# A change to a kernel

A Trainium2 kernel in Tile. Each change is traced through the code before it is run; then its result is given, and at the end why.

## The inputs

From the reference program:

~~~python
D_MODEL = 1024
BATCH = 1
SEQ = 256
DEPTH = 2
CHUNK = 64
D_MIX = D_MODEL
GLA_HEADS = 4
GLA_WIDTH = D_MIX // 2
GLA_DV = GLA_WIDTH // GLA_HEADS
GLA_DK = GLA_DV // 2
GLA_GATE_RANK = 16
GLA_GATE_NORMALIZER = 16.0
SGU_WIDTH = D_MIX - GLA_WIDTH
SGU_GROUPS = 4
SGU_GROUP_DIM = SGU_WIDTH // SGU_GROUPS
SGU_WINDOW = 128
COL_Q = GLA_HEADS * GLA_DK
COL_K = GLA_HEADS * GLA_DK
COL_V = GLA_WIDTH
COL_R = GLA_WIDTH
COL_A = GLA_GATE_RANK
COL_SU = SGU_WIDTH
COL_SV = SGU_WIDTH
IN_COLS = COL_Q + COL_K + COL_V + COL_R + COL_A + COL_SU + COL_SV
PEER_HEADS = 8
PEER_NKEYS = 128
PEER_EXPERTS = PEER_NKEYS * PEER_NKEYS
PEER_TOPK = 16
PEER_DQ = 256
PEER_DQ_HALF = PEER_DQ // 2
PEER_HK = PEER_HEADS * PEER_TOPK
PEER_TOKEN_BLOCK = 128
LN_EPS = 1e-5
ALPHA = (2.0 * DEPTH) ** 0.25
BETA = (8.0 * DEPTH) ** -0.25
kernel_name = "hybrid_gla_gmlp_peer_deepnorm"
_drawn_inputs = setup_inputs
def setup_inputs(seed: int = 0) -> dict:
    key = jax.random.key(seed)
    ks = jax.random.split(key, 24)
    L, D = DEPTH, D_MODEL
    nrm = lambda k, shape, s: jax.random.normal(k, shape, jnp.float32) * s
    return {
        "x": nrm(ks[0], (BATCH, SEQ, D), 1.0),
        "ln_in_g": 1.0 + nrm(ks[1], (D,), 0.02),
        "ln_in_b": nrm(ks[2], (D,), 0.02),
        "w_in": nrm(ks[3], (L, D, IN_COLS), D ** -0.5),
        "w_gate_up": nrm(ks[4], (L, GLA_GATE_RANK, GLA_HEADS * GLA_DK), GLA_GATE_RANK ** -0.5),
        "b_gate": nrm(ks[5], (L, GLA_HEADS * GLA_DK), 0.1),
        "gla_norm_g": 1.0 + nrm(ks[6], (L, GLA_DV), 0.02),
        "sgu_ln_g": 1.0 + nrm(ks[7], (L, SGU_WIDTH), 0.02),
        "sgu_ln_b": nrm(ks[8], (L, SGU_WIDTH), 0.02),
        "sgu_w": nrm(ks[9], (L, SGU_GROUPS, SGU_WINDOW, SGU_WINDOW), SGU_WINDOW ** -0.5),
        "sgu_b": 1.0 + nrm(ks[10], (L, SGU_GROUPS, SGU_WINDOW), 0.02),
        "w_out": nrm(ks[11], (L, D_MIX, D), BETA * D_MIX ** -0.5),
        "ln1_g": 1.0 + nrm(ks[12], (L, D), 0.02),
        "ln1_b": nrm(ks[13], (L, D), 0.02),
        "peer_wq": nrm(ks[14], (L, D, PEER_HEADS * PEER_DQ), D ** -0.5),
        "peer_k1": nrm(ks[15], (L, PEER_NKEYS, PEER_DQ_HALF), PEER_DQ_HALF ** -0.5),
        "peer_k2": nrm(ks[16], (L, PEER_NKEYS, PEER_DQ_HALF), PEER_DQ_HALF ** -0.5),
        "peer_u": nrm(ks[17], (L, PEER_EXPERTS, D), D ** -0.5),
        "peer_v": nrm(ks[18], (L, PEER_EXPERTS, D), BETA * PEER_HEADS ** -0.5),
        "ln2_g": 1.0 + nrm(ks[19], (L, D), 0.02),
        "ln2_b": nrm(ks[20], (L, D), 0.02),
    }
def setup_inputs(seed=0):
    import zlib
    import numpy as np
    out = dict(_drawn_inputs(seed))
    spreads = {}
    factors = {'b_gate': 4.451,
     'gla_norm_g': 7.632,
     'sgu_ln_g': 7.729,
     'sgu_ln_b': 21.806,
     'sgu_b': 7.116}
    for name, (base, spread) in spreads.items():
        noise = np.random.default_rng([zlib.crc32(name.encode()), seed]).standard_normal(out[name].shape)
        drawn = base * np.exp(spread * noise) if base else spread * noise
        out[name] = __import__('jax').numpy.asarray(drawn.astype(out[name].dtype))
    for name, factor in factors.items():
        out[name] = (out[name] * factor).astype(out[name].dtype)
    return out
~~~

## The kernel

This version passes the check below. Parts that the changes do not touch are left out, as marked.

~~~python
from contextlib import ExitStack
import numpy as np
import concourse.bass as bass
import concourse.tile as tile
from concourse import mybir
F32 = mybir.dt.float32
F32R = mybir.dt.float32r
F16 = mybir.dt.float16
U32 = mybir.dt.uint32
I32 = mybir.dt.int32
AF = mybir.ActivationFunctionType
OP = mybir.AluOpType
# ... lines 13 to 16 left out
T = 256
D = 1024
NB = 2
DC = 8
H = 4
ALPHA = (2.0 * L) ** 0.25
EPS = 1e-5
NK = 128
PH = 8
TK = 16
RECTS = [(0, 1, 16), (1, 1, 8), (2, 2, 5), (4, 4, 3), (8, 8, 1)]
NCAND = sum(na * nb for _, na, nb in RECTS)
NEG = -3.0e38
GS = 2.0 ** 15
RAW, HI, LO = 4, 3, 2
# ... lines 32 to 38 stand in the diff
class Trunk:
    def __init__(self, ctx, tc, a, dbg=None):
        self.tc, self.nc, self.a = tc, tc.nc, a
        self.dbg = dbg or {}
        nc = self.nc
        self.cp = ctx.enter_context(tc.tile_pool(name="const", bufs=1))
        self.hp = ctx.enter_context(tc.tile_pool(name="hres", bufs=1))
        self.ring = ctx.enter_context(tc.tile_pool(name="ring", bufs=2))
        self.sm = ctx.enter_context(tc.tile_pool(name="small", bufs=4))
        self.ps = ctx.enter_context(tc.tile_pool(name="ps", bufs=4, space=PSUM))
        cp = self.cp
        self.h = self.hp.tile([128, NB, D], F32, name="h")
        for b in range(NB):
            nc.sync.dma_start(self.h[:, b], a["x"][b * 128:(b + 1) * 128, :])
        self.ident = cp.tile([128, 128], F32, name="ident")
        nc.sync.dma_start(self.ident, a["ident"])
        self.iota = cp.tile([128, 128], F32, name="iota")
# ... lines 56 to 63 stand in the diff
    def raw(self):
        r = self.ring.tile([128, 1024], F32, name="raw", tag="raw", bufs=RAW)
        return r
    def load(self, src):
        raw = self.raw()
        self.nc.sync.dma_start(raw, src)
        return raw
    def split_hi(self, raw):
        hi = self.ring.tile([128, 1024], F32R, name="whi", tag="whi", bufs=HI)
        self.nc.scalar.copy(hi, raw)
        return hi
    def split_lo(self, raw, hi):
        lo = self.ring.tile([128, 1024], F32R, name="wlo", tag="wlo", bufs=LO)
        self.nc.vector.tensor_tensor(lo, raw, hi.bitcast(F32), op=OP.subtract)
        return lo
    def chunk(self, src, keep=None):
        raw = self.load(src)
        if keep is None:
            hi = self.split_hi(raw)
            return hi, self.split_lo(raw, hi)
        pool, n = keep
        hi = pool.tile([128, 1024], F32R, name="khi", tag="khi", bufs=n)
        self.nc.scalar.copy(hi, raw)
        lo = pool.tile([128, 1024], F32R, name="klo", tag="klo", bufs=n)
        self.nc.vector.tensor_tensor(lo, raw, hi.bitcast(F32), op=OP.subtract)
        return hi, lo
    def mm(self, out, pairs, start, stop):
        n = len(pairs)
        for i, (l, r) in enumerate(pairs):
            self.nc.tensor.matmul(out, lhsT=l, rhs=r, start=start and i == 0, stop=stop and i == n - 1)
    def rsqrt(self, out, var, scale=1.0):
        nc = self.nc
        n = var.shape[-1]
        t = self.sm.tile([128, 8], F32, name="rs")
        nc.vector.tensor_scalar(t[:, :n], var, scale, EPS, op0=OP.mult, op1=OP.add)
        nc.gpsimd.tensor_tensor(out, t[:, :n], self.mhalf[:, :n], op=OP.pow)
    def norm_stats(self, y):
        nc = self.nc
        k = y.shape[-1] // 512
# ... lines 103 to 110 left out
    def layer_norm(self, y, g, b):
        nc = self.nc
        mv, rs = self.norm_stats(y)
        nc.vector.scalar_tensor_tensor(y, y, mv[:, 0:1], g, op0=OP.subtract, op1=OP.mult)
        nc.vector.scalar_tensor_tensor(y, y, rs, b, op0=OP.mult, op1=OP.add)
    def load_vec(self, vec, pool):
        r = pool.tile([128, D], F32, name="vec", tag="vec", bufs=2)
        self.nc.sync.dma_start(r, vec.to_broadcast([128, D]))
        return r
    def transpose_quarter(self, src, b, q, xh, xl, later=None):
        nc = self.nc
        p = self.bank("b")
        for i in range(4):
            dc = q * 4 + i
            nc.tensor.transpose(p[:, i * 128:(i + 1) * 128], src[:, b, dc * 128:(dc + 1) * 128], self.ident)
        pv = p.rearrange("p (c t) -> p c t", c=4)
        hi = xh[:, q * 4:q * 4 + 4, b * 128:(b + 1) * 128]
        lo = xl[:, q * 4:q * 4 + 4, b * 128:(b + 1) * 128]
        nc.scalar.copy(hi, pv)
        def low():
            nc.vector.tensor_tensor(lo, pv, hi.bitcast(F32), op=OP.subtract)
        if later is None:
            low()
        else:
            later.append(low)
    def norm_sub(self, b, nm, g):
        for hf in range(2):
            w = slice(hf * 512, (hf + 1) * 512)
            y = self.h[:, b, w]
            self.nc.vector.scalar_tensor_tensor(y, y, nm, g[:, w], op0=OP.add, op1=OP.mult)
    def norm_scale(self, b, hf, rs, be, out, later):
        nc = self.nc
        w = slice(hf * 512, (hf + 1) * 512)
        y = self.h[:, b, w]
        nc.vector.scalar_tensor_tensor(y, y, rs, be[:, w], op0=OP.mult, op1=OP.add)
        if out is None:
            self.transpose_quarter(self.h, b, hf, self.xh, self.xl, later)
        else:
            nc.sync.dma_start(out[b * 128:(b + 1) * 128, w], y)
    def feature_hi(self, out, hi, ts=slice(0, T)):
        for x in (self.xh, self.xl):
            for dc in range(DC):
                self.mm(out[:, ts], [(hi[:, dc * 128:(dc + 1) * 128], x[:, dc, ts])], x is self.xh and dc == 0, False)
# ... lines 154 to 159 stand in the diff
    def token_part(self, bank, b, ch, c0=0):
        ts = slice(b * 128, (b + 1) * 128)
        for k, (hi, lo) in enumerate(ch):
            ds = [((c0 + k) * 2 + i, slice(i * 512, (i + 1) * 512)) for i in range(2)]
            for dc, w in ds:
                self.mm(bank, [(self.xh[:, dc, ts], hi[:, w]), (self.xl[:, dc, ts], hi[:, w])], dc == 0, False)
            for dc, w in ds:
                self.mm(bank, [(self.xh[:, dc, ts], lo[:, w])], False, dc == DC - 1)
    def token_mm(self, c0, l):
        banks = [self.bank("a") for _ in range(NB)]
        for c in range(0, 4, 2):
# ... lines 171 to 174 left out
    def sv_begin(self, l, keep):
        ch = [self.chunk(self.a["wmix"][l, C_SV + k], None if k < 2 else keep) for k in range(4)]
        banks = []
        def block():
            banks.append(self.bank("a"))
            self.token_part(banks[-1], len(banks) - 1, ch)
        return banks, block
    def rows_mm(self, banks, pieces, n):
        for b in range(NB):
            x = slice(b * 128, (b + 1) * 128)
            for hfs in ((0,), (1,)) if b == NB - 1 and len(pieces) > 1 else ((0, 1),):
                for at, xh, xl, hi, lo in pieces:
                    for hf in hfs:
                        f = slice(hf * 512, (hf + 1) * 512)
                        self.mm(banks[b][hf], [(xh[:, x], hi[:, f]), (xl[:, x], hi[:, f])], at == 0, False)
                    for hf in hfs:
                        f = slice(hf * 512, (hf + 1) * 512)
                        self.mm(banks[b][hf], [(xh[:, x], lo[:, f])], False, at == n - 1)
# ... lines 193 to 204 left out
    def bn_norm(self, b, st, g, be, out=None):
# ... lines 206 to 210 left out
        nc.vector.tensor_scalar(t, mv[:, 1:2], EPS, None, op0=OP.add)
        nc.vector.tensor_scalar(nm, mv[:, 0:1], -1.0, None, op0=OP.mult)
# ... lines 213 to 219 left out
    def output_norm(self, banks, g, be, out):
        nc = self.nc
        for b in range(NB):
            st = self.sm.tile([128, 2, 6], F32, name="bnst")
            for hf in range(2):
                hs = self.h[:, b, hf * 512:(hf + 1) * 512]
                nc.vector.scalar_tensor_tensor(hs, hs, ALPHA, banks[b][hf], op0=OP.mult, op1=OP.add)
                nc.vector.bn_stats(st[:, hf], hs)
            self.bn_norm(b, st, g, be, out)
    def residual_norm(self, banks, g, be, between):
        nc, sm = self.nc, self.sm
        for b in range(NB):
            s = sm.tile([128, 2], F32, name="rsum")
            for hf in range(2):
                hs = self.h[:, b, hf * 512:(hf + 1) * 512]
                nc.vector.scalar_tensor_tensor(hs, hs, ALPHA, banks[b][hf], op0=OP.mult, op1=OP.add,
                                               accum_out=s[:, hf:hf + 1])
            m = sm.tile([128, 2], F32, name="rnm")
            nc.vector.tensor_scalar(m[:, 1:2], s[:, 0:1], s[:, 1:2], -1.0 / (32 * D), op0=OP.add, op1=OP.mult)
            nc.vector.tensor_scalar(m[:, 0:1], s[:, 0:1], s[:, 1:2], -1.0 / D, op0=OP.add, op1=OP.mult)
            v = sm.tile([128, 2], F32, name="rvar")
            for hf in range(2):
                junk = self.bank("b")
                nc.scalar.activation(junk, self.h[:, b, hf * 512:(hf + 1) * 512], AF.Square, bias=m[:, 1:2],
                                     scale=1.0 / 32, accum_out=v[:, hf:hf + 1])
            def var():
                t = sm.tile([128, 1], F32, name="rve")
                nc.vector.tensor_scalar(t, v[:, 0:1], v[:, 1:2], EPS, op0=OP.add, op1=OP.add)
# ... lines 248 to 254 left out
    def mixer(self, l, banks):
        nc, a, sm = self.nc, self.a, self.sm
        with self.tc.tile_pool(name=f"mix{l}", bufs=1) as mp:
            vn = mp.tile([128, NB, 512], F32, name="vn")
            for b in range(NB):
                nc.scalar.activation(vn[:, b], banks[b], AF.Gelu)
# ... lines 261 to 263 left out
            nc.gpsimd.dma_start(cM, a["gm"])
            aT = mp.tile([17, T], F32, name="aT")
            nc.gpsimd.memset(aT, 1.0)
            hi, lo = self.chunk(a["wmix"][l, C_A])
            p = self.bank("a")
            self.feature_mm(p[:, :T], hi, lo)
            nc.scalar.copy(aT[0:16], p[0:16, :T])
            lgh = mp.tile([128, NB, T], F32R, name="lgh")
            lgl = mp.tile([128, NB, T], F32R, name="lgl")
            z = self.bank("b")
# ... lines 274 to 281 left out
            nc.vector.scalar_tensor_tensor(lg, z, 0.0, ab, op0=OP.min, op1=OP.subtract)
            self.dump("d_lg", lg)
            lgv = lg.rearrange("p (b c) -> p b c", b=NB)
            nc.scalar.copy(lgh, lgv)
            nc.vector.tensor_tensor(lgl, lgv, lgh.bitcast(F32), op=OP.subtract)
            kT = mp.tile([128, 2, T], F32, name="kT")
            qm = mp.tile([128, 2, 2, T], F32, name="qm")
            nc.gpsimd.memset(qm, 0.0)
            def project(c0, hp):
                hi, lo = self.chunk(a["wmix"][l, c0 + hp])
                p = self.bank("a")
# ... lines 293 to 303 left out
            for hp in range(2):
                cs = slice(hp * 128, (hp + 1) * 128)
                for b in range(NB):
                    for q in range(2):
                        e = self.bank("b")
                        m = cM[:, b + q * 4:b + q * 4 + 4].rearrange("p a b -> p (a b)")
                        self.mm(e, [(lgh[:, b, cs], m), (lgl[:, b, cs], m)], True, True)
                        nc.scalar.activation(dd[:, hp, b, q * 4:q * 4 + 4], e.rearrange("p (a b) -> p a b", b=128),
# ... lines 312 to 314 left out
            nc.sync.dma_start(msk, a["gmask"])
            lng = mp.tile([128, 512], F32, name="lng")
            nc.sync.dma_start(lng, a["sgu_ln_g"][l:l + 1].to_broadcast([128, 512]))
            lnb = mp.tile([128, 512], F32, name="lnb")
            nc.sync.dma_start(lnb, a["sgu_ln_b"][l:l + 1].to_broadcast([128, 512]))
# ... lines 320 to 325 left out
            nc.sync.dma_start(gg, a["gla_g"][l:l + 1].to_broadcast([128, 128]))
            late = lambda w, lv: w.rearrange("p (n e c) -> p n e c", e=2, c=1 << lv)[:, :, 1]
            both = lambda w: w.unsqueeze(1).to_broadcast([w.shape[0], 2, *w.shape[1:]])
# ... lines 329 to 331 left out
            for hp in range(2):
                for b in range(NB):
                    n = 8 - b
                    kb = kT[:, hp, b * 128:(b + 1) * 128].unsqueeze(1).to_broadcast([128, n, 128])
                    nc.gpsimd.tensor_tensor(kk[:, hp, b, :n], dd[:, hp, b, :n], kb, op=OP.mult)
                for b in range(NB):
                    ts = slice(b * 128, (b + 1) * 128)
                    for lv in range(7):
                        d = late(dd[:, hp, b, lv + 1 - b], lv)
                        nc.vector.tensor_tensor(qq[:, hp, b, lv].rearrange("p x (n c) -> p x n c", c=1 << lv), both(d),
                                                qm[:, hp, :, ts].rearrange("p x (n e c) -> p x n e c", e=2,
                                                                           c=1 << lv)[:, :, :, 1], op=OP.mult)
                nc.vector.tensor_tensor(qx[:, hp], both(dd[:, hp, 1, 7]), qm[:, hp, :, 128:256], op=OP.mult)
            at = mp.tile([128, H, 3, 128], F32, name="at")
            for hp in range(2):
                hs = slice(hp * 2, hp * 2 + 2)
                pd = self.bank("b")
                for b in range(NB):
                    ts = slice(b * 128, (b + 1) * 128)
                    nc.tensor.matmul(pd[:, b * 256:(b + 1) * 256], lhsT=kT[:, hp, ts], rhs=qm[:, hp, :, ts],
                                     start=True, stop=True)
                for b in range(NB):
                    p = [self.bank("b") for _ in range(2)]
                    pl = [p[lv // 4][:, (lv % 4) * 128:(lv % 4 + 1) * 128] for lv in range(7)]
                    for lv in range(7):
                        nc.tensor.matmul(pl[lv], lhsT=kk[:, hp, b, lv + 1 - b], rhs=qq[:, hp, b, lv],
                                         start=True, stop=True)
                    d = at[:, hs, b]
                    nc.vector.tensor_tensor(d, pd[:, b * 256:(b + 1) * 256].rearrange("p (x t) -> p x t", x=2),
                                            both(self.ident), op=OP.mult)
                    for lv in range(5):
                        c = 1 << lv
                        nc.vector.copy_predicated(
                            d.rearrange("p x (n e c) -> p x n e c", e=2, c=c)[:, :, :, 1],
                            both(late(msk[:, lv].bitcast(U32), lv)), pl[lv].rearrange("p (x n c) -> p x n c", x=2, c=c))
                    half = [v.rearrange("p (x t) -> p x t", x=2) for v in pl]
                    for r in (0, 64):
                        nc.scalar.copy(d[r:r + 32, :, r + 32:r + 64], half[5][r:r + 32, :, r // 2:r // 2 + 32])
                    nc.scalar.copy(d[0:64, :, 64:128], half[6][0:64])
                p = self.bank("b")
                nc.tensor.matmul(p[:, :256], lhsT=kk[:, hp, 0, 0], rhs=qx[:, hp], start=True, stop=True)
                nc.scalar.copy(at[:, hs, 2], p[:, :256].rearrange("p (x t) -> p x t", x=2))
            self.dump("d_at", at)
# ... lines 375 to 378 left out
            for b in range(NB):
                nc.scalar.copy(vv[:, b], banks[b])
# ... lines 381 to 384 left out
            for b in range(NB):
                nc.scalar.activation(sr[:, b], banks[b], AF.Silu)
                nc.vector.tensor_tensor(sr[:, b].rearrange("p (h c) -> p h c", h=H),
                                        sr[:, b].rearrange("p (h c) -> p h c", h=H),
                                        gg.unsqueeze(1).to_broadcast([128, H, 128]), op=OP.mult)
            for b in range(NB):
                p = self.bank("b")
                for h in range(H):
                    hs = slice(h * 128, (h + 1) * 128)
                    pr = [(at[:, h, b], vv[:, b, hs])]
                    if b == 1:
                        pr.append((at[:, h, 2], vv[:, 0, hs]))
                    self.mm(p[:, hs], pr, True, True)
                sq = mp.tile([128, 128], F32, name="sq")
                ms = sm.tile([128, 4], F32, name="ms")
                for h in range(H):
                    hs = slice(h * 128, (h + 1) * 128)
                    nc.scalar.activation(sq, p[:, hs], AF.Square, accum_out=ms[:, h:h + 1])
                ri = sm.tile([128, 4], F32, name="ri")
                self.rsqrt(ri, ms, 1.0 / 128)
                for h in range(H):
                    hs = slice(h * 128, (h + 1) * 128)
                    nc.vector.scalar_tensor_tensor(cat[:, b, hs], p[:, hs], ri[:, h:h + 1], sr[:, b, hs],
                                                   op0=OP.mult, op1=OP.mult)
            chl = mp.tile([128, 2, DC, T], F32R, name="chl", tag="m1")
# ... lines 410 to 413 left out
            for b in range(NB):
                nc.scalar.activation(uu[:, b], banks[b], AF.Gelu)
            for b in range(NB):
                p = self.bank("b")
                for g in range(4):
                    gs = slice(g * 128, (g + 1) * 128)
                    nc.tensor.matmul(p[:, gs], lhsT=sw[:, g], rhs=vn[:, b, gs], start=True, stop=True)
                for g in range(4):
                    gs = slice(g * 128, (g + 1) * 128)
                    nc.vector.scalar_tensor_tensor(cat[:, b, 512 + g * 128:640 + g * 128], p[:, gs], sb[:, g:g + 1],
                                                   uu[:, b, gs], op0=OP.add, op1=OP.mult)
            for b in range(NB):
                self.transpose_quarter(cat, b, 1, ch, cl)
            banks = [[self.bank("a") for _ in range(2)] for _ in range(NB)]
            for ds in (range(DC - MKEEP), range(DC - MKEEP, DC)):
                keep = (mp, MKEEP) if ds.stop == DC else None
                if keep:
                    g = self.load_vec(a["ln1_g"][l:l + 1], mp)
                    b_ = self.load_vec(a["ln1_b"][l:l + 1], mp)
                self.rows_mm(banks, [(dc, ch[:, dc], cl[:, dc], *self.chunk(a["wmix"][l, C_OUT + dc], keep))
                                     for dc in ds], DC)
            raws = [self.load(a["wmix"][l, C_WQ + c]) for c in range(EARLY)]
            his = [self.split_hi(r) for r in raws]
            los = [self.split_lo(r, hi) for r, hi in zip(raws, his)]
# ... lines 438 to 446 stand in the diff
        nc, a, sm = self.nc, self.a, self.sm
        with self.tc.tile_pool(name=f"peer{l}", bufs=1) as pp:
            wpool = self.tc.tile_pool(name=f"w{l}", bufs=1)
            kt = pp.tile([128, 2, 128], F32, name="kt")
            nc.sync.dma_start(kt, a["kT"][l])
            sel = pp.tile([128, T // 4, 3, 4, 2], F16, name="sel")
            g1 = pp.tile([128, T], F32, name="g1")
            g16 = pp.tile([128, T], F16, name="g16")
            scr = {}
            W = wpool.__enter__().tile([128, SPLIT, T], F32, name="W")
            W2 = pp.tile([128, 128 - SPLIT, T], F32, name="W2")
            off = [(SPLIT - 44) * T]
            def rows(j0, j1, ts=slice(0, T)):
                assert j1 <= SPLIT or j0 >= SPLIT
                return W[:, j0:j1, ts] if j1 <= SPLIT else W2[:, j0 - SPLIT:j1 - SPLIT, ts]
            def cut(j0, j1):
                return [(x, y) for x, y in ((j0, min(j1, SPLIT)), (max(j0, SPLIT), j1)) if x < y]
            def scratch(name, shape, dt=F32):
                n = int(np.prod(shape[1:]))
                v = W.rearrange("p j t -> p (j t)")[:, off[0]:off[0] + n]
                off[0] += n
                assert off[0] <= SPLIT * T
                if dt is not F32:
                    v = v.bitcast(dt)
                names = "abcde"[:len(shape) - 1]
                v = v.rearrange("p (%s) -> p %s" % (" ".join(names), " ".join(names)),
                                **{c: s for c, s in zip(names, shape[1:])})
                scr[name] = v
                return v
# ... lines 476 to 492 stand in the diff
                    for vals, v, i in lists:
                        nc.vector.max(v[:, r], vals)
                    for vals, v, i in lists:
                        nc.vector.max_index(i[:, r], v[:, r], vals)
                    if r.start == 0:
                        for vals, v, i in lists:
                            nc.vector.match_replace(out=vals, in_to_replace=v[:, r], in_values=vals, imm_value=NEG)
# ... lines 500 to 519 stand in the diff
            def softmax_div(b):
                s = sm.tile([128, PH], F32, name="sums")
                nc.vector.tensor_reduce(s, ex[:, b], axis=AX.X, op=OP.add)
# ... lines 523 to 561 stand in the diff
                    nc.scalar.mul(oh[:, 3, t], oh[:, 1, t], g1[:, g * 4 + t:g * 4 + t + 1])
            def gates_pe(oh):
                p = self.bank("b")
                for t in range(4):
                    self.mm(p[:, t * 128:(t + 1) * 128], [(oh[:, 0, t], oh[:, k, t]) for k in (2, 3)], True, True)
                return p
            def gates(g, p):
                ts = slice(g * 4, g * 4 + 4)
                J = state["j"]
                pv = p.rearrange("p (t j) -> p j t", t=4)
                for x, y in cut(0, J):
                    w = rows(x, y, ts)
                    nc.vector.scalar_tensor_tensor(w, w, 1.0 / GS, pv[:, x:y], op0=OP.mult, op1=OP.mult)
# ... lines 575 to 605 stand in the diff
                raws = {i: self.load(src[i]) for i in range(EARLY, RAW - 1)}
                lo = los.pop(0)
                mid, post, late = {}, {}, {}
                at = lambda d, i, f: d.setdefault(i, []).append(f)
                debt = 0.0
                ng = 0
# ... lines 612 to 628 stand in the diff
                        raws[i + RAW - 1] = self.load(src[i + RAW - 1])
                    for f in post.pop(i, []):
                        f()
# ... lines 632 to 645 stand in the diff
                                    nc.tensor.matmul(p2[:, b * 128:(b + 1) * 128], lhsT=q[:, b * 128:(b + 1) * 128],
# ... lines 647 to 663 stand in the diff
                    while pieces and debt > 0 and i >= wait:
                        c, f = pieces.pop(0)
                        if c == "pe":
                            at(mid, i + 2, f)
                            if not any(x[0] == "pe" for x in pieces):
                                wait = i + 3
                            continue
                        f()
                        debt -= c
                    if i > 20 and not pieces:
                        first = i if first is None else first
                        n = min(-(-(T // 4) * (i + 1 - first) // (LASTG + 16 - first)), T // 4)
                        while ng < n:
                            oh = hots(ng)
                            def g_mid(g=ng, oh=oh):
                                pg = gates_pe(oh)
                                at(post, i + 3, lambda: gates(g, pg))
                            post.setdefault(i + 1, []).insert(0, lambda g=ng, oh=oh: hots_act(g, oh))
                            at(mid, i + 2, g_mid)
                            ng += 1
                assert not (mid or post or late) and ng == T // 4 and not pieces
            banks = [[self.bank("a") for _ in range(2)] for _ in range(NB)]
            def w_parts(j):
                ws = pp.tile([128, 2, 2, T], F32R, name="ws", tag="oh", bufs=2)
                nc.scalar.copy(ws[:, 0], rows(j, j + 2))
                nc.vector.tensor_tensor(ws[:, 1], rows(j, j + 2), ws[:, 0].bitcast(F32), op=OP.subtract)
# ... lines 690 to 695 left out
            with self.tc.tile_pool(name=f"tail{l}", bufs=1) as tp:
# ... lines 697 to 703 left out
                wt = tp.tile([128, 2, VKEEP, T], F32R, name="wt")
                nc.scalar.copy(wt[:, 0], rows(last, 128))
                nc.vector.tensor_tensor(wt[:, 1], rows(last, 128), wt[:, 0].bitcast(F32), op=OP.subtract)
# ... lines 707 to 714 left out
                return sv
    def run(self):
        nc, a = self.nc, self.a
        with self.tc.tile_pool(name="vin", bufs=1) as vp:
            g = self.load_vec(a["ln_in_g"], vp)
            b_ = self.load_vec(a["ln_in_b"], vp)
            self.input_norm(g, b_)
            sv, block = self.sv_begin(0, (vp, 2))
            for _ in range(NB):
                block()
        for l in range(L):
            begun = self.mixer(l, sv)
# ... lines 727 to 732 stand in the diff
def trunk(tc, a, dbg=None):
    with ExitStack() as ctx:
        Trunk(ctx, tc, a, dbg).run()
def constants():
    n = 128
    u = np.arange(n)[:, None]
    x = np.arange(n)[None, :]
    gm = np.zeros((n, 9, n), np.float32)
    gm[:, 0] = x < u
    mask = np.zeros((n, 5, n), np.float32)
    for lv in range(7):
        c = 1 << lv
        start = (x // (2 * c)) * 2 * c + c
        second = (x // c) % 2 == 1
        gm[:, 1 + lv] = np.where(second, (u >= start) & (u <= x), (u > x) & (u < start))
# ... lines 748 to 754 stand in the diff
    cc = np.ascontiguousarray
    w_in = f["w_in"]
    o = np.cumsum([0, 256, 256, 512, 512, 16, 512, 512])
    q, k, v, r, aw, su, sv = [w_in[:, :, o[i]:o[i + 1]] for i in range(7)]
    wm = np.zeros((L, NCH, 128, 1024), np.float32)
    def feat(w):
        n = w.shape[2] // 128
        return w.reshape(L, DC, 128, n, 128).transpose(0, 3, 2, 1, 4).reshape(L, n, 128, 1024)
    def tok(w):
        return w.reshape(L, 4, 2, 128, 512).transpose(0, 1, 3, 2, 4).reshape(L, 4, 128, 1024)
    wm[:, C_Q:C_Q + 2] = feat(q)
    wm[:, C_K:C_K + 2] = feat(k)
    wm[:, C_A].reshape(L, 128, DC, 128)[:, :, :, :16] = aw.reshape(L, DC, 128, 16).transpose(0, 2, 1, 3)
# ... lines 768 to 773 left out
    ut = cc(f["peer_u"].reshape(L, 128, 128, DC, 128).transpose(0, 2, 4, 3, 1)).reshape(L, 128, 128, 1024)
    vt = cc(f["peer_v"].reshape(L, 128, 128, 1024).transpose(0, 2, 1, 3))
    d = {
        "x": cc(f["x"].reshape(T, D)),
        "ln_in_g": cc(f["ln_in_g"].reshape(1, D)), "ln_in_b": cc(f["ln_in_b"].reshape(1, D)),
        "wmix": wm, "ut": ut, "vt": vt,
        "kT": cc(np.stack([f["peer_k1"], f["peer_k2"]], 1).transpose(0, 3, 1, 2)),
        "wgu": cc(np.concatenate([f["w_gate_up"], f["b_gate"][:, None, :]], 1)),
# ... lines 782 to 788 left out
def kernel(**inputs):
# ... lines 790 to 793 left out
    a = {k: nc.dram_tensor(k, v.shape, mybir.dt.from_np(v.dtype), kind="ExternalInput").ap()
         for k, v in arrays.items()}
    a["out"] = nc.dram_tensor("out", (T, D), F32, kind="ExternalOutput").ap()
# ... lines 797 to 799 left out
    return np.asarray(r.results[0]["out"]).reshape(1, T, D)
~~~

## The check

Each version is built for the chip and then run in the instruction-level simulator with its race detector on. The run must end, and the outputs must be finite and agree with the reference within bounds. A version can fail by a data race, a semaphore race, a deadlock, NaN or inf, wrong values, a read of memory that it has not written, or a refusal by the build. The simulator fills memory that was never written with NaN and refuses most reads of bytes that still belong to an earlier tile. Tile gives a tile its slot at its first write; tiles of one tag take their slots in the order in which the code first writes them, while other ready work may be reordered; a deadlock over slots is found when the kernel is built.

## Change 1, to the kernel above

~~~diff
--- before.py
+++ after.py
@@ -32,7 +32,7 @@
 EARLY = 2
 SPLIT = 112
 VKEEP, MKEEP = 8, 4
-RATE = 1.45
+RATE = 1.25
 LASTG = 122
 C_Q, C_K, C_A, C_SV, C_V, C_R, C_SU, C_OUT, C_WQ = 0, 2, 4, 5, 9, 13, 17, 21, 29
 NCH = 45
@@ -56,8 +56,9 @@
         self.iota16 = cp.tile([128, 128], F16, name="iota16")
         self.mhalf = cp.tile([128, 8], F32, name="mhalf")
         nc.gpsimd.memset(self.mhalf, -0.5)
-        self.xh = self.hp.tile([128, DC, T], F32R, name="xh")
-        self.xl = self.hp.tile([128, DC, T], F32R, name="xl")
+        self.xx = self.hp.tile([128, DC, 2, T], F32R, name="xx")
+        self.xh, self.xl = self.xx[:, :, 0], self.xx[:, :, 1]
+        self.lut = cp.tile([128, 2, 16], F16, name="lut")
     def bank(self, tag):
         b = self.ps.tile([128, 512], F32, name="bank_" + tag, tag=tag)
         return b
@@ -154,6 +155,13 @@
     def feature_lo(self, out, lo, ts=slice(0, T)):
         for dc in range(DC):
             self.mm(out[:, ts], [(lo[:, dc * 128:(dc + 1) * 128], self.xh[:, dc, ts])], False, dc == DC - 1)
+    def wide_hi(self, out, hi, ts=slice(0, T)):
+        for dc in range(DC):
+            self.mm(out[:, :, ts], [(hi[:, dc * 128:(dc + 1) * 128], self.xx[:, dc, :, ts])], dc == 0, False)
+    def wide_lo(self, out, lo, ts=slice(0, T)):
+        self.feature_lo(out[:, 0], lo, ts)
+    def wide_bank(self):
+        return self.bank("a").rearrange("p (e t) -> p e t", e=2)
     def feature_mm(self, out, hi, lo):
         self.feature_hi(out, hi)
         self.feature_lo(out, lo)
@@ -438,9 +446,9 @@
             qs = []
             def between():
                 for hi, lo in zip(his, los):
-                    qs.append(self.bank("a"))
-                    self.feature_hi(qs[-1], hi, slice(0, 128))
-                    self.feature_lo(qs[-1], lo, slice(0, 128))
+                    qs.append(self.wide_bank())
+                    self.wide_hi(qs[-1], hi, slice(0, 128))
+                    self.wide_lo(qs[-1], lo, slice(0, 128))
             self.residual_norm(banks, g, b_, between=between)
             return his, los, qs
     def peer(self, l, his, los, qs):
@@ -476,17 +484,21 @@
             S = scratch("S", [128, NB, PH, 2, NK])
             v16 = scratch("v16", [128, NB, PH, 2, TK])
             i16 = scratch("i16", [128, NB, PH, 2, TK], U32)
-            f16 = scratch("f16", [128, NB, PH, 2, TK])
             cand = scratch("cand", [128, NB, PH, NCAND])
-            cide = scratch("cide", [128, NB, PH, NCAND])
             sc = scratch("sc", [128, NB, PH, TK])
             pos = scratch("pos", [128, NB, PH, TK], U32)
-            posf = scratch("posf", [128, NB, PH, TK])
-            eid = scratch("eid", [128, NB, PH * TK])
-            hot = scratch("hot", [128, 4, NCAND])
+            idx = scratch("idx", [128, NB, 2, PH * TK])
             ex = scratch("ex", [128, NB, PH, TK])
-            eti = scratch("eti", [128, NB, 128], I32)
-            eti2 = scratch("eti2", [128, NB, 128], I32)
+            half = lambda name, shape: scratch(name, [*shape[:-1], shape[-1] // 2]).bitcast(F16)
+            k12 = half("k12", [128, NB, PH, 2, TK])
+            step1 = half("step1", [128, PH, TK])
+            pos2 = half("pos2", [128, PH * TK, 2])
+            begin = half("begin", [128, PH * TK])
+            at_least = half("at_least", [128, PH * TK, 16])
+            prod = half("prod", [128, PH * TK, 16])
+            sum8 = half("sum8", [128, PH * TK, 8])
+            sum4 = half("sum4", [128, PH * TK, 4])
+            sum2 = half("sum2", [128, PH * TK, 2])
             pieces = []
             def top16(*lists):
                 for r in (slice(0, 8), slice(8, 16)):
@@ -500,20 +512,17 @@
             def stage1(h, half):
                 top16(*[(S[:, b, h, half], v16[:, b, h, half], i16[:, b, h, half]) for b in range(NB)])
             def candidates(b):
-                nc.vector.tensor_copy(f16[:, b], i16[:, b])
-                nc.vector.tensor_scalar(f16[:, b, :, 0], f16[:, b, :, 0], 128.0, None, op0=OP.mult)
-                for src, dst in ((v16, cand), (f16, cide)):
-                    o = 0
-                    for a0, na, nb in RECTS:
-                        x1 = src[:, b, :, 0, a0:a0 + na].unsqueeze(3).to_broadcast([128, PH, na, nb])
-                        x2 = src[:, b, :, 1, 0:nb].unsqueeze(2).to_broadcast([128, PH, na, nb])
-                        d = dst[:, b, :, o:o + na * nb].rearrange("p h (a b) -> p h a b", a=na)
-                        nc.vector.tensor_tensor(d, x1, x2, op=OP.add)
-                        o += na * nb
+                nc.vector.tensor_copy(k12[:, b], i16[:, b])
+                o = 0
+                for a0, na, nb in RECTS:
+                    x1 = v16[:, b, :, 0, a0:a0 + na].unsqueeze(3).to_broadcast([128, PH, na, nb])
+                    x2 = v16[:, b, :, 1, 0:nb].unsqueeze(2).to_broadcast([128, PH, na, nb])
+                    d = cand[:, b, :, o:o + na * nb].rearrange("p h (a b) -> p h a b", a=na)
+                    nc.vector.tensor_tensor(d, x1, x2, op=OP.add)
+                    o += na * nb
             def stage2(b, h):
                 top16(*[(cand[:, b, x], sc[:, b, x], pos[:, b, x]) for x in (h, h + 1)])
             def softmax_exp(b):
-                nc.vector.tensor_copy(posf[:, b], pos[:, b])
                 nc.vector.tensor_tensor(ex[:, b], sc[:, b], sc[:, b, :, 0:1].to_broadcast([128, PH, TK]),
                                         op=OP.subtract)
                 nc.scalar.activation(ex[:, b], ex[:, b], AF.Exp)
@@ -523,39 +532,64 @@
                 nc.vector.tensor_scalar(s, s, 1.0 / GS, None, op0=OP.mult)
                 nc.vector.reciprocal(s, s)
                 nc.vector.tensor_tensor(ex[:, b], ex[:, b], s.unsqueeze(2).to_broadcast([128, PH, TK]), op=OP.mult)
-            def lookup(b, h, k0):
-                for k in range(k0, k0 + 8):
-                    nc.vector.scalar_tensor_tensor(hot[:, k % 4], self.iota[:, :NCAND], posf[:, b, h, k:k + 1],
-                                                   cide[:, b, h], op0=OP.is_equal, op1=OP.mult,
-                                                   accum_out=eid[:, b, h * TK + k:h * TK + k + 1])
+            pairs = lambda x: x.rearrange("p k (i e) -> p k i e", e=2)
+            twice = lambda x: x.unsqueeze(2).to_broadcast([128, PH * TK, 8, 2])
+            row16 = lambda x: x.rearrange("p (i e) -> p i e", e=2).unsqueeze(1).to_broadcast([128, PH * TK, 8, 2])
+            by_k = lambda x: x.unsqueeze(2).to_broadcast([128, PH, TK, 16])
+            heads = lambda x: x.rearrange("p (h k) r -> p h k r", h=PH)
+            def add_up(out):
+                nc.vector.tensor_tensor(sum8, prod[:, :, 0:8], prod[:, :, 8:16], op=OP.add)
+                nc.vector.tensor_tensor(sum4, sum8[:, :, 0:4], sum8[:, :, 4:8], op=OP.add)
+                nc.vector.tensor_tensor(sum2, sum4[:, :, 0:2], sum4[:, :, 2:4], op=OP.add)
+                nc.vector.tensor_tensor(out, sum2[:, :, 0], sum2[:, :, 1], op=OP.add)
+            def first_key(b):
+                k1 = k12[:, b, :, 0]
+                nc.vector.tensor_copy(step1[:, :, 0:1], k1[:, :, 0:1])
+                nc.vector.tensor_tensor(step1[:, :, 1:], k1[:, :, 1:], k1[:, :, :-1], op=OP.subtract)
+                nc.vector.tensor_copy(pos2, pos[:, b].rearrange("p h k -> p (h k)").unsqueeze(2)
+                                      .to_broadcast([128, PH * TK, 2]))
+                nc.vector.tensor_tensor(pairs(at_least), twice(pos2), row16(self.lut[:, 0]), op=OP.is_ge)
+                nc.vector.tensor_tensor(heads(prod), heads(at_least), by_k(step1), op=OP.mult)
+            def first_sum(b):
+                add_up(idx[:, b, 0])
+                nc.vector.tensor_tensor(pairs(prod), pairs(at_least), row16(self.lut[:, 1]), op=OP.mult)
+            def second_place(b):
+                add_up(begin)
+                nc.vector.tensor_tensor(pos2, pos2, begin.unsqueeze(2).to_broadcast([128, PH * TK, 2]),
+                                        op=OP.subtract)
+                nc.vector.tensor_tensor(pairs(at_least), twice(pos2), row16(self.iota16[:, 0:16]), op=OP.is_equal)
+            def second_key(b):
+                nc.vector.tensor_tensor(heads(prod), heads(at_least), by_k(k12[:, b, :, 1]), op=OP.mult)
+                add_up(idx[:, b, 1])
             def finish_pe(b):
                 p = self.bank("b")
-                nc.tensor.transpose(p[:, 0:128], eid[:, b], self.ident)
-                nc.tensor.transpose(p[:, 128:256], ex[:, b].rearrange("p h k -> p (h k)"), self.ident)
+                for k, x in enumerate((idx[:, b, 0], idx[:, b, 1], ex[:, b].rearrange("p h k -> p (h k)"))):
+                    nc.tensor.transpose(p[:, k * 128:(k + 1) * 128], x, self.ident)
                 fin[b] = p
             def finish(b):
                 ts = slice(b * 128, (b + 1) * 128)
                 p = fin[b]
                 out = lambda k: sel[:, b * 32:(b + 1) * 32, k]
                 two = lambda x: x.rearrange("p (g t) -> p g t", t=4).unsqueeze(3).to_broadcast([128, 32, 4, 2])
-                nc.vector.tensor_copy(eti[:, b], p[:, 0:128])
-                nc.vector.tensor_scalar(eti2[:, b], eti[:, b], 7, None, op0=OP.arith_shift_right)
-                nc.vector.tensor_copy(out(0), two(eti2[:, b]))
-                nc.vector.tensor_scalar(eti2[:, b], eti[:, b], 127, None, op0=OP.bitwise_and)
-                nc.vector.tensor_copy(out(1), two(eti2[:, b]))
-                nc.vector.tensor_copy(g16[:, ts], p[:, 128:256])
+                for k in range(2):
+                    nc.vector.tensor_copy(out(k), two(p[:, k * 128:(k + 1) * 128]))
+                nc.vector.tensor_copy(g16[:, ts], p[:, 256:384])
                 nc.vector.tensor_copy(g1[:, ts], g16[:, ts])
-                nc.vector.tensor_tensor(out(2), two(p[:, 128:256]), two(g1[:, ts]), op=OP.subtract)
+                nc.vector.tensor_tensor(out(2), two(p[:, 256:384]), two(g1[:, ts]), op=OP.subtract)
+            def add_halves(out, p):
+                nc.scalar.copy(out, p[:, 1])
+                nc.vector.tensor_tensor(out, out, p[:, 0], op=OP.add)
             fin = {}
+            both = [None]
             state = {"j": 0, "t": 0}
             def hots(g):
                 oh = pp.tile([128, 4, 4, 128], F16, name="oh", tag="oh", bufs=2)
-                pairs = lambda x: x.rearrange("p k t (i e) -> p (k t) i e", e=2)
-                idx = lambda k0, k1: sel[:, g, k0:k1].rearrange("p k t e -> p (k t) e").unsqueeze(2) \
+                pair4 = lambda x: x.rearrange("p k t (i e) -> p (k t) i e", e=2)
+                val = lambda k0, k1: sel[:, g, k0:k1].rearrange("p k t e -> p (k t) e").unsqueeze(2) \
                     .to_broadcast([128, 4 * (k1 - k0), 64, 2])
                 iota = self.iota16.rearrange("p (i e) -> p i e", e=2).unsqueeze(1).to_broadcast([128, 8, 64, 2])
-                nc.vector.tensor_tensor(pairs(oh[:, 0:2]), iota, idx(0, 2), op=OP.is_equal)
-                nc.vector.tensor_tensor(pairs(oh[:, 2:3]), pairs(oh[:, 1:2]), idx(2, 3), op=OP.mult)
+                nc.vector.tensor_tensor(pair4(oh[:, 0:2]), iota, val(0, 2), op=OP.is_equal)
+                nc.vector.tensor_tensor(pair4(oh[:, 2:3]), pair4(oh[:, 1:2]), val(2, 3), op=OP.mult)
                 return oh
             def hots_act(g, oh):
                 for t in range(4):
@@ -575,31 +609,28 @@
                 for x, y in cut(J, 128):
                     nc.scalar.mul(rows(x, y, ts), pv[:, x:y], 1.0 / GS)
                 state["t"] = g * 4 + 4
-            def evict(j, p):
+            def evict(j, x):
                 tt = state["t"]
-                pv = p.rearrange("p (j t) -> p j t", j=2)
                 if tt < T:
-                    nc.scalar.activation(rows(j, j + 2, slice(tt, T)), pv[:, :, tt:], AF.Gelu)
+                    nc.scalar.activation(rows(j, j + 2, slice(tt, T)), x[:, :, tt:], AF.Gelu)
                 state["j"] = j + 2
                 if tt > 0:
-                    tmp = pp.tile([128, 2, T], F32, name="tmp", tag="tmp", bufs=1)
-                    nc.scalar.activation(tmp[:, :, :tt], pv[:, :, :tt], AF.Gelu)
+                    nc.scalar.activation(x[:, :, :tt], x[:, :, :tt], AF.Gelu)
                     w = rows(j, j + 2, slice(0, tt))
-                    return lambda: nc.vector.tensor_tensor(w, w, tmp[:, :, :tt], op=OP.mult)
+                    return lambda: nc.vector.tensor_tensor(w, w, x[:, :, :tt], op=OP.mult)
             pieces = []
             def retrieval():
                 for b in range(NB):
-                    pieces.append((2.5, lambda b=b: candidates(b)))
+                    pieces.append((1.6, lambda b=b: candidates(b)))
                     for h in range(0, PH, 2):
-                        pieces.append((1.3, lambda b=b, h=h: stage2(b, h)))
+                        pieces.append((1.5, lambda b=b, h=h: stage2(b, h)))
                     pieces.append((0.5, lambda b=b: softmax_exp(b)))
-                    for h in range(PH):
-                        for k0 in (0, 8):
-                            pieces.append((1.5, lambda b=b, h=h, k0=k0: lookup(b, h, k0)))
+                    for w, f in ((3.2, first_key), (2.5, first_sum), (2.9, second_place), (2.5, second_key)):
+                        pieces.append((w, lambda b=b, f=f: f(b)))
                     pieces.append((0.5, lambda b=b: softmax_div(b)))
                     pieces.append(("pe", lambda b=b: finish_pe(b)))
                 for b in range(NB):
-                    pieces.append((2.0, lambda b=b: finish(b)))
+                    pieces.append((1.6, lambda b=b: finish(b)))
             src = [a["wmix"][l, C_WQ + c] for c in range(16)] + [a["ut"][l, j] for j in range(128)]
             NI = len(src)
             with self.tc.manual_schedule(engines=ORDERED):
@@ -612,17 +643,13 @@
                 first = None
                 wait = 0
                 p = None
-                for i in range(NI + 4):
+                for i in range(NI + 5):
                     if i + 2 < NI:
                         his.append(self.split_hi(raws[i + 2]))
                     if i < NI:
                         ts = slice(128 if i < EARLY else 0, T)
-                        if i < EARLY:
-                            p = qs[i]
-                        elif i < 16 or i % 2 == 0:
-                            p = self.bank("a")
-                        o = p[:, :T] if i < 16 else p[:, (i % 2) * T:(i % 2 + 1) * T]
-                        self.feature_hi(o, his.pop(0), ts)
+                        p = qs[i] if i < EARLY else self.wide_bank()
+                        self.wide_hi(p, his.pop(0), ts)
                     if i + 1 < NI:
                         nlo = los.pop(0) if los else self.split_lo(raws.pop(i + 1), his[0])
                     if i + RAW - 1 < NI:
@@ -632,14 +659,14 @@
                     for f in mid.pop(i, []):
                         f()
                     if i < NI:
-                        self.feature_lo(o, lo, ts)
+                        self.wide_lo(p, lo, ts)
                     for f in late.pop(i, []):
                         f()
                     lo = nlo
                     if i < 16:
                         def q_out(i=i, p=p):
-                            q = pp.tile([128, T], F32, name="qp", tag="tmp", bufs=1)
-                            nc.scalar.copy(q, p[:, :T])
+                            q = pp.tile([128, T], F32, name="qp", tag="qp", bufs=2)
+                            add_halves(q, p)
                             def score():
                                 p2 = self.bank("b")
                                 for b in range(NB):
@@ -647,17 +674,22 @@
                                                      rhs=kt[:, i % 2], start=True, stop=True)
                                 def s_out():
                                     nc.scalar.copy(S[:, :, i // 2, i % 2], p2[:, :T].rearrange("p (b n) -> p b n", b=NB))
-                                    pieces.append((2.0, lambda: stage1(i // 2, i % 2)))
+                                    pieces.append((2.2, lambda: stage1(i // 2, i % 2)))
                                     if i == 15:
                                         retrieval()
-                                at(post, i + 2, s_out)
-                            at(mid, i + 1, score)
+                                at(post, i + 3, s_out)
+                            at(mid, i + 2, score)
                         at(post, i + 1, q_out)
-                    elif i < NI and i % 2 == 1:
+                    elif i < NI:
                         def e_out(i=i, p=p):
-                            f = evict(i - 17, p)
-                            if f:
-                                at(late, i + 2, f)
+                            if i % 2 == 0:
+                                both[0] = pp.tile([128, 2, T], F32, name="both", tag="both", bufs=2)
+                            x = both[0]
+                            add_halves(x[:, i % 2], p)
+                            if i % 2:
+                                f = evict(i - 17, x)
+                                if f:
+                                    at(late, i + 2, f)
                         at(post, i + 1, e_out)
                     if i > 2:
                         debt = min(debt + RATE, 2 * RATE)
@@ -727,6 +759,9 @@
             if l == 0:
                 nc.sync.dma_start(self.iota, a["iota"])
                 nc.gpsimd.tensor_copy(self.iota16, self.iota)
+                lut = self.cp.tile([128, 2, 16], F32, name="lut32")
+                nc.sync.dma_start(lut, a["lut"])
+                nc.gpsimd.tensor_copy(self.lut, lut)
             self.dump("d_h1", self.h) if l == 0 else None
             sv = self.peer(l, *begun)
             self.dump("d_h2", self.h) if l == 0 else None
@@ -748,7 +783,9 @@
         if lv < 5:
             mask[:, lv] = (u // (2 * c) == x // (2 * c)) & ((u // c) % 2 == 0) & second
     gm[:, 8] = u <= x
-    return {"ident": np.eye(n, dtype=np.float32), "gm": (gm / 16.0).astype(np.float32),
+    begin = np.array([16 * 0, 16, 24, 29, 34, 37, 40, 43] + list(range(46, 54)), np.float32)
+    lut = np.stack([begin, np.diff(begin, prepend=0)])[None].repeat(n, 0).astype(np.float32)
+    return {"lut": lut, "ident": np.eye(n, dtype=np.float32), "gm": (gm / 16.0).astype(np.float32),
             "gmask": mask, "iota": np.ascontiguousarray(np.broadcast_to(x.astype(np.float32), (n, n)))}
 def pack(inputs):
     f = {k: np.asarray(v) for k, v in inputs.items()}
~~~

### Trace

1. The diff, hunk by hunk.
 - `RATE` drops from 1.45 to 1.25.
 - `xh` and `xl` become views of one tile `xx` [128, 8, 2, 256]; a const tile `lut` is added.
 - `wide_hi`, `wide_lo` and `wide_bank` are new, on PSUM tag "a".
 - `between` uses wide banks for the early queries.
 - The scratch list inside `W` is redrawn, with F16 views.
 - `lookup` becomes `first_key`, `first_sum`, `second_place` and `second_key`; `finish_pe` and `finish` follow.
 - `evict` works in place on an SBUF tile. Tag "tmp" (bufs=1) is replaced by "qp" (bufs=2) and "both" (bufs=2).
 - The loop runs to `NI + 5`, with later `score` and `s_out`.
 - `lut32` is loaded and copied at layer 0; `constants` gains `lut`.

2. Wide matmul. `wide_hi` streams `xx[:, dc, :, ts]`: 2 x 256 = 512 columns, one bank; for early chunks 2 x 128. Only `dc == 0` has start. Half 0 receives hi·xh, half 1 hi·xl, and `wide_lo` adds lo·xh to half 0 with start False, where the bits are already set. For i = 0 and 1 the second start comes at columns 128:256 of each half. The Trainium skill's PSUM page says that this clears bits over the bank, not data, and the first 128-token group has finished by then. The values stand.

3. `add_halves`: ACT copies `p[:, 1]`, then DVE reads `out` and `p[:, 0]` of the same bank. Could the two engines collide? The DVE add reads `out`, which ACT writes, so the data dependency orders them. The add has one PSUM operand.

4. PSUM slots. A bank "a" is written in trip i and read by post i+1, after trip i+1 has taken its own; two are live of four. On "b", `fin[0]` and `fin[1]` can be held together while scores are already done, and gates start only when `pieces` is empty.

5. "qp" and "both". `q` of i is written at post i+1 and read at mid i+2, after q of i+1 is written: two live, two slots. For a pair ending at odd i, `both` is last read in late i+2; the next pair starts in post i+2 on the other slot, and the first slot returns in post i+4. No slot cycle. The last evict is post 144 and its multiply late 145, inside `range(149)`.

6. Scratch bounds. `off` starts at 68·256 = 17408 and the end is 28672, so 11264 words are available. S 4096, v16 512, i16 512, cand 864 (NCAND = 16+8+10+12+8 = 54), sc 256, pos 256, idx 512, ex 256 give 7264. The halves are 256+64+128+64+1024+1024+512+256+128 = 3456. The sum 10720 fits the assert.

7. Could evictions overwrite scratch still in use? Row 68 is written by the pair with i-17 = 68, so from about i = 86. The work is 16·2.2 = 35.2 plus 2·19.7 plus 3.2, 77.8 in all; at 1.25 per trip from i = 3 this is about 63 trips, plus the 3-trip wait. It ends near i = 70, before row 68.

8. Lookup arithmetic. Row starts from RECTS are 0, 16, 24, 29, 34, 37, 40, 43, 46..53, equal to `begin`. Summing `step1` over rows whose start is at most pos telescopes to k1[a]; summing the differences gives begin[a]; `pos2 - begin` selects k2. All are integers far below 2048 and so exact in F16. Broadcast shapes [128,128,8,2] and [128,8,16,16] agree on both sides. `k12` is written in `candidates` before use, and `step1` whole in `first_key`. The old eid was k1·128 + k2, so `out(0)` and `out(1)` keep their meaning. `finish_pe` fills 384 of 512 columns.

9. `lut` is written by gpsimd before `peer(0)`. The copying of `constants()` into the arrays is in left-out lines, so nothing is concluded there.

10. SBUF space, since two tags grew in the phase where `W` lives. Bytes per partition, all live inside the manual schedule:
 - `W` 112·256·4 = 114688; `W2` 16384.
 - `h` 8192; `xx` 16384. Subtotal 155648.
 - ring: raw 4·4096, whi 3·4096, wlo 2·4096 = 36864. Subtotal 192512.
 - pp: kt 1024, sel 3072, g1 1024, g16 512, oh 2·4096 = 8192. Subtotal 206336.
 - qp 2·1024 = 2048, both 2·2048 = 4096. Subtotal 212480.
 - const: ident 512, iota 512, iota16 256, mhalf 32, lut 64, lut32 128 = 1504. Total 213984, before any tile of the "small" pool.

11. What is the limit? The Trainium skill's SBUF page gives 224 KiB active less 16 KiB of DMA-descriptor scratch, about 208 KiB, or about 212,800 bytes. The printed tiles alone exceed it by about 1,200. Does the earlier kernel contradict that? Its "tmp" took 2048 instead of 6144, and it had no lut: 213984 - 4096 - 192 = 209696. That leaves about 3,100 bytes for "small", whose printed tiles (rs, bnst, rsum, rnm, rvar, rve, ms, ri, sums and a few more, four slots each) come to roughly 2 KiB padded. So the earlier version fits under the same limit, barely.

12. Could any listed tile be absent then? `W` holds both the scratch and the evictions during the loop, so its pool is open; ring, hres and const live for the whole run; the mixer and vin pools are closed and not counted. Nothing removed by the diff frees pool space, since the dropped scratch lived inside `W`. A smaller descriptor reservation set in the left-out `kernel` lines would change the limit, but no printed line shows one.

13. Weighing. Dataflow, slots, PSUM groups and lookup arithmetic close. The remaining fault is space: 4 KiB more in `peer`, plus the lut tiles, take the sum past 208 KiB, and it is met at build time on every schedule. The forecast is a refusal by the build for want of SBUF, with the uncertainty resting on the exact limit.

Verdict before the run: the build refuses it (chance of passing: 36 in 100).

### Result

The version was refused by the build.

~~~text
ValueError: Not enough space for pool "w0" with 112 kb per partition, max_allocated=0 in MemoryType.SB. There was 109.125 kb per partition left
  Pool allocated at kernel.py:464
  line 835, in kernel: trunk(tc, a)
  line 769, in trunk: with ExitStack() as ctx:
~~~

## Trying a fix

Steps 10 to 13 found this fault: pool "w0" asks for 112 KiB, and 109.125 KiB are left, so 2944 bytes are missing. A repair can free that from "qp" and "both", 6144 bytes together, without losing the two live queries or closing a slot cycle.

~~~diff
--- before.py
+++ after.py
@@ -500,4 +500,5 @@
             sum4 = half("sum4", [128, PH * TK, 4])
             sum2 = half("sum2", [128, PH * TK, 2])
+            qp = scratch("qp", [128, 2, T])
             pieces = []
             def top16(*lists):
@@ -666,5 +667,5 @@
                     if i < 16:
                         def q_out(i=i, p=p):
-                            q = pp.tile([128, T], F32, name="qp", tag="qp", bufs=2)
+                            q = qp[:, i % 2]
                             add_halves(q, p)
                             def score():
@@ -684,5 +685,5 @@
                         def e_out(i=i, p=p):
                             if i % 2 == 0:
-                                both[0] = pp.tile([128, 2, T], F32, name="both", tag="both", bufs=2)
+                                both[0] = pp.tile([128, 2, T], F32, name="both", tag="both", bufs=1)
                             x = both[0]
                             add_halves(x[:, i % 2], p)
@@ -690,5 +691,5 @@
                                 f = evict(i - 17, x)
                                 if f:
-                                    at(late, i + 2, f)
+                                    at(late, i + 1, f)
                         at(post, i + 1, e_out)
                     if i > 2:
~~~

The queries move into W: 10720 + 512 = 11232 of 11264 words, and they are done before evictions reach those rows. One "both" slot suffices once its multiply runs in late i+1, before the next pair's first write in post i+2. That frees 4096 bytes against 2944 missing. The risks are a later fault that the refusal hid, such as an access pattern, a left-out pool or the loading of `lut`. Chance of passing: 77 in 100.

The patched version passed the check.

The run confirms that the smaller layout builds and passes, though the patched version was not run on a chip. It cures the shortage and keeps both queries live. It gives up the second "both" slot: the next pair's first copy must wait for the previous pair's multiply, now one trip earlier. The printed code also shows `lut32` and `self.iota` held after their copies: 640 bytes together, another place to save but not enough alone.

## Why change 1 failed

The rule is that all SBUF pools open together must fit in one partition: by the Trainium skill's SBUF page, 224 − 16 = about 208 KiB. The change added 4288 bytes outside `W`: 4096 from the tags and 192 from `lut` and `lut32`. By subtraction the passing kernel had 1344 bytes spare, and that margin protected it. The scratch dropped from `W` gives nothing back, since it lived inside the one tile.

On a chip. The build refuses this version, so no program exists and nothing reaches a chip.

The trace in hindsight. Steps 10 and 11 decided it. The message's figures leave about 1,800 bytes for the "small" pool and unprinted tiles, close to step 11's "roughly 2 KiB", which was an estimate resting partly on left-out lines.

Step 12 is false in "Nothing removed by the diff frees pool space": the removed "tmp" tag freed 2048 bytes of the peer pool, which step 11 itself had subtracted. The total is unaffected.

Step 9 rested on left-out lines. On step 12's doubt about a different reservation, the result agrees with 208 KiB, but the message prints what was left and not the limit. The failing version did not run. The patched version did, and its pass bears out the wide matmuls, the lookup and the loading of `lut`; for "qp", "both" and the last multiply it tests the patched layout and not step 5's.

To carry over. When a change adds or enlarges tiles, tags or slots in any SBUF pool, add up in bytes every SBUF pool open in the fullest phase against about 208 KiB; savings inside a large tile whose own size stays the same do not offset the growth.
